# A change to a kernel

A Trainium2 kernel in Tile for eight cores. Each change is traced through the code before it is run; then its result is given, and at the end why.

## The inputs

From the reference program:

~~~python
D_MODEL = 1024
BATCH = 1
SEQ = 128
DEPTH = 1
DEC_BATCH = 1
DEC_SEQ = 1024
PAST_LEN = 128
GRID_W = 64
N_FOURIER_GROUPS = 4
FOURIER_GROUP = D_MODEL // 8
D_FOURIER = N_FOURIER_GROUPS * FOURIER_GROUP
N_HEADS = 8
QK_NOPE = D_MODEL // 16
QK_ROPE = D_MODEL // 32
V_DIM = D_MODEL // 16
Q_RANK = D_MODEL // 4
KV_RANK = D_MODEL // 8
D_ATTN = N_HEADS * V_DIM
ROPE_THETA = 10000.0
EPS = 1e-6
Q_BLOCK = 128
SPLITS = (D_FOURIER, D_FOURIER, Q_RANK, KV_RANK, QK_ROPE, D_ATTN, D_MODEL, D_MODEL)
D_IN = 2 * D_FOURIER + Q_RANK + KV_RANK + QK_ROPE + D_ATTN + 2 * D_MODEL
kernel_name = 'fnet_mla_gated_hybrid_dit_step'
_drawn_inputs = setup_float32
def setup_float32(seed: int = 0) -> dict:
    key = jax.random.key(0)
    ks = jax.random.split(key, 20)
    f32 = jnp.float32
    def nrm(k, shape, scale=1.0):
        return jax.random.normal(k, shape, dtype=f32) * scale
    return {
        'x_prompt': nrm(ks[0], (BATCH, SEQ, D_MODEL)),
        'x_sample': nrm(ks[1], (DEC_BATCH, DEC_SEQ, D_MODEL)),
        'cache_ckv': nrm(ks[2], (DEC_BATCH, DEPTH, PAST_LEN, KV_RANK)),
        'cache_krope': nrm(ks[3], (DEC_BATCH, DEPTH, PAST_LEN, QK_ROPE)),
        'c': nrm(ks[4], (DEC_BATCH, D_MODEL)),
        'c_ctx': nrm(ks[5], (D_MODEL,)),
        'w_ada': nrm(ks[6], (DEPTH, D_MODEL, 3 * D_MODEL), 0.5 * D_MODEL ** -0.5),
        'b_ada': nrm(ks[7], (DEPTH, 3 * D_MODEL), 0.02),
        'w_in': nrm(ks[8], (DEPTH, D_MODEL, D_IN), D_MODEL ** -0.5),
        'q_norm_g': 1.0 + nrm(ks[9], (DEPTH, Q_RANK), 0.02),
        'w_uq': nrm(ks[10], (DEPTH, Q_RANK, N_HEADS * (QK_NOPE + QK_ROPE)), Q_RANK ** -0.5),
        'kv_norm_g': 1.0 + nrm(ks[11], (DEPTH, KV_RANK), 0.02),
        'w_ukv': nrm(ks[12], (DEPTH, KV_RANK, N_HEADS * (QK_NOPE + V_DIM)), KV_RANK ** -0.5),
        'w_f_out': nrm(ks[13], (DEPTH, D_FOURIER, D_MODEL), D_FOURIER ** -0.5),
        'w_a_out': nrm(ks[14], (DEPTH, D_ATTN, D_MODEL), D_ATTN ** -0.5),
        'w_out': nrm(ks[15], (DEPTH, D_MODEL, D_MODEL), D_MODEL ** -0.5),
        'final_norm_g': 1.0 + nrm(ks[16], (D_MODEL,), 0.02),
    }
def setup_float32(seed=0):
    import zlib
    import numpy as np
    out = dict(_drawn_inputs(seed))
    spreads = {}
    factors = {'cache_ckv': 8.0,
     'cache_krope': 8.0,
     'q_norm_g': 8.0,
     'w_uq': 3.951,
     'final_norm_g': 2.857}
    for name, (base, spread) in spreads.items():
        noise = np.random.default_rng([zlib.crc32(name.encode()), seed]).standard_normal(out[name].shape)
        drawn = base * np.exp(spread * noise) if base else spread * noise
        out[name] = __import__('jax').numpy.asarray(drawn.astype(out[name].dtype))
    for name, factor in factors.items():
        out[name] = (out[name] * factor).astype(out[name].dtype)
    return out
def setup_inputs():
    return {k: jnp.asarray(v).astype(jnp.bfloat16) for k, v in setup_float32(0).items()}
~~~

## The kernel

This version passes the check below. Parts that the changes do not touch are left out, as marked.

~~~python
import numpy as np
import concourse.bass as bass
import concourse.tile as tile
from concourse import mybir
from concourse.libnrt import PhysicalAddress
from concourse.kernels.custom_comms.operand import get_peer_info
ALLC = ("core_a", "core_b", "hbm")
G = [list(range(8))]
F32 = mybir.dt.float32
F16 = mybir.dt.float16
BF = mybir.dt.bfloat16
AF = mybir.ActivationFunctionType
ALU = mybir.AluOpType
EPS = 1e-6
QSCALE = 96.0 ** -0.5
def input_shard_spec():
    return {
        "x_prompt": (None, ALLC, None),
        "x_sample": (None, ALLC, None),
        "w_ada": (None, None, ALLC),
        "b_ada": (None, ALLC),
        "w_ukv": (None, None, ("core_a", "core_b")),
    }
def _tables():
    f16 = np.float16
    ident = np.eye(128)
    a = np.arange(128)
    ang = 2 * np.pi * np.outer(a, a) / 128
    blk = np.kron(np.eye(16), np.ones((8, 8)))
    til = np.zeros((128, 128))
    til[0:8] = np.kron(np.ones((1, 16)), np.eye(8))
    for (d, c0, g) in ((0, 8, -1.0), (8, 0, 1.0), (16, 24, -1.0), (24, 16, 1.0)):
        for i in range(8):
            til[96 + c0 + i, d + i] = g
    cst = np.concatenate([ident, np.cos(ang), np.sin(ang), blk, til], 1).astype(f16)
# ... lines 36 to 51 left out
    seq = np.zeros((2, 128, 2, 4, 512), f16)
    pr = np.zeros((2, 128, 2, 64), f16)
# ... lines 54 to 69 left out
def _chip(arm):
    base = arm.logical - arm.logical % 8
    cores = [PhysicalAddress(arm.pa.node_id, arm.pa.rid, pnc) for pnc in range(8)]
    return arm.logical % 8, {q.to_logical() - base: q for q in cores}
def kernel(tc, ins, outs):
# ... lines 75 to 79 left out
    V, A, P, T = nc.vector, nc.scalar, nc.gpsimd, nc.tensor
    from contextlib import ExitStack
    with ExitStack() as st:
        sb = st.enter_context(tc.sbuf_pool(name="sb", bufs=1))
        wk = st.enter_context(tc.sbuf_pool(name="wk", bufs=2))
        pmm = st.enter_context(tc.psum_pool(name="pmm", bufs=2))
        psm = st.enter_context(tc.psum_pool(name="psm", bufs=3))
        pst = st.enter_context(tc.psum_pool(name="pst", bufs=2))
        po = st.enter_context(tc.psum_pool(name="po", bufs=1))
        st.enter_context(tc.manual_schedule())
        def mm(dt=F32, n=512):
            return pmm.tile([128, n], dt, name="mm", tag="mm")
        def m2(dt=F32, n=512):
            return psm.tile([128, n], dt, name="m2", tag="ps")
        def pi(ap):
            return ap.rearrange("q (p i) -> q p i", p=2)
        def ip(ap):
            return ap.rearrange("q (i p) -> q p i", p=2)
        modA = sb.tile([128, 8, 6], F32, name="modA")
        ckvA = sb.tile([128, 8, 144], F16, name="ckvA")
        K = [sb.tile([128, 8, 144], F16, name=f"K{a}") for a in range(2)]
        Kc = [sb.tile([128, 128], F16, name=f"Kc{a}") for a in range(2)]
        Qs = sb.tile([128, 2, 8, 64], F16, name="Qs")
        Qp = sb.tile([128, 2, 8, 8], F16, name="Qp")
        uR = sb.tile([128, 8, 144], BF, name="uR")
        XR = sb.tile([128, 8, 144], BF, name="XR")
        H = sb.tile([128, 2, 8, 160], F16, name="H")
        Mr = sb.tile([128, 8, 144], BF, name="Mr")
        yA = [sb.tile([128, 8, 512], BF, name=f"yA{h}") for h in range(2)]
        yP = sb.tile([128, 8, 128], BF, name="yP")
        hT = H[:, 0]
        cc = st.enter_context(tc.collective(replica_groups=G, shared_outs=[modA[:], ckvA[:], K[0][0:96], K[1][0:96], Qs[0:96], Qp[0:96], uR[:], XR[:], H[:, 1], Mr[:], yA[0][:], yA[1][:], yP[:]], sems=14))
        S = list(cc.sems)
        def gather(out, in_, pat, a2a=False):
            s = S.pop(0)
            inc = cc.remote_dma_broadcast_einops(out, in_, remote_sem=s, **({"rearrange": pat} if a2a else {"repeat": pat}))
            cc.wait_inc(s, inc, acquire=[out])
        def to_peer(out, in_):
            s = S.pop(0)
            for arm in tc.SwitchCoreId([mybir.EngineType.Pool], n=128):
                r, chip = _chip(arm)
                i = get_peer_info(arm.pa, chip[r ^ 1])
                cc.remote_dma(out, in_, remote_sem=s, pid=i.peer_pid, routing_id=i.peer_routing_id, dma_engine_mask=i.peer_dma_mask)
                cc.wait_inc(s, bin(i.peer_dma_mask).count("1"), acquire=[out])
        def to_root(pairs):
            ss_ = [S.pop(0) for _ in pairs]
            for arm in tc.SwitchCoreId([mybir.EngineType.Pool], n=128):
                r, chip = _chip(arm)
                i = get_peer_info(arm.pa, chip[0])
                tot = sum(bin(get_peer_info(q, chip[0]).peer_dma_mask).count("1") for q in chip.values())
                for s, (out, in_) in zip(ss_, pairs):
                    cc.remote_dma(out[:, r, :], in_, remote_sem=s, pid=i.peer_pid, routing_id=i.peer_routing_id, dma_engine_mask=i.peer_dma_mask)
                    if r == 0:
                        cc.wait_inc(s, tot, acquire=[out])
        hist = []
        def sync_dep(a, b):
            tc.add_manual_dep(a.ins, b.ins.name, mybir.DependencyInfo(mybir.DependencyClass.Sync, mybir.DependencyReason.DATA), reason="pace")
        def load(out, in_, lag=2, after=None):
            d = nc.sync.dma_start(out=out, in_=in_)
            if lag and len(hist) >= lag:
                sync_dep(d, hist[-lag])
            if after is not None:
                sync_dep(d, after)
            hist.append(d)
        winv = ins["w_in"][0].rearrange("(k p) n -> p k n", p=128)
        def wtile(name, n, tag=None):
            return sb.tile([128, 8, n], BF, name=name, tag=tag or name)
        def load_w(t, c0, c1, lag=2, after=None):
            for h in range(2):
                load(t[:, 4 * h:4 * h + 4, :], winv[:, 4 * h:4 * h + 4, c0:c1], lag, after)
        xt = sb.tile([128, 1024], BF, name="xt")
        xp = sb.tile([128, 128], BF, name="xp")
        cs = sb.tile([128, 2, 8], BF, name="cs")
        wada = sb.tile([128, 8, 384], BF, name="wada")
        bada = sb.tile([128, 3], BF, name="bada")
        cst = sb.tile([128, 640], F16, name="cst")
        nc.sync.dma_start(out=cs[:, 0, :], in_=ins["c"][0].rearrange("(p k) -> p k", k=8))
        nc.scalar.dma_start(out=cs[:, 1, :], in_=ins["c_ctx"].rearrange("(p k) -> p k", k=8))
        A.preload_act_table_set("natural_log_exp_and_others")
        wadav = ins["w_ada"][0].rearrange("(p k) n -> p k n", k=8)
        nc.sync.dma_start(out=wada[:, 0:4, :], in_=wadav[:, 0:4, :])
        nc.sync.dma_start(out=xt[:], in_=ins["x_sample"][0])
        nc.sync.dma_start(out=wada[:, 4:8, :], in_=wadav[:, 4:8, :])
        nc.sync.dma_start(out=bada[:], in_=ins["b_ada"][0].rearrange("(i m) -> m i", i=3))
        nc.sync.dma_start(out=cst[:], in_=cst_d[:, :])
        nc.sync.dma_start(out=xp[:], in_=ins["x_prompt"][0].rearrange("t (k d) -> (t k) d", k=8))
        ident, dftc = cst[:, 0:128], cst[:, 128:384]
        wlr = wtile("wlr", 416)
        load(wlr[:, 0:4, :], winv[:, 0:4, 1024:1440], 0)
        pid = nc.sync.partition_id()
        par = nc.sync.snap(pid % 2)
        onc = sb.tile([128, 2, 128], BF, name="onc")
        wrm = sb.tile([128, 512], BF, name="wrm")
        epsT = sb.tile([128, 1], F32, name="epsT")
        half = sb.tile([128, 1], F32, name="half")
        ss = sb.tile([128, 2], F32, name="ss")
        nm = sb.tile([128, 2, 5], F16, name="nm")
        Vt = sb.tile([128, 10, 2, 65], BF, name="Vt")
# ... lines 178 to 180 left out
        def warm(n):
            pw_ = po.tile([128, 512], F32, name="pwarm", tag="pr")
            for _ in range(n):
                T.matmul(pw_[:], wrm[:, 0:128], wrm[:], start=True, stop=True)
        warm(10)
        ex = sb.tile([128, 2, 8], F32, name="ex")
# ... lines 187 to 189 left out
        sc16 = sb.tile([128, 8, 2], F16, name="sc16")
# ... lines 191 to 197 left out
        def rows(t, v):
            ap = t[96:97] if v else t[96:128]
            if len(ap.shape) > 2:
                ap = ap.rearrange("p r c -> p (r c)") if len(ap.shape) == 3 else ap.rearrange("p a r c -> p (a r c)")
            P.memset(ap.bitcast(F32), one2 if v else 0.0)
        for t in (Qs, Qp, K[0], Kc[0], K[1], Kc[1]):
            rows(t, 0)
        for t in (K[0], Kc[0], K[1], Kc[1]):
            rows(t, 1)
        junk = sb.tile([128, 1024], BF, name="junk")
        rs = sb.tile([128, 2], F32, name="rs")
        A.activation(junk[:], xt[:], AF.Square, accum_out=ss[:, 0:1])
        A.activation(rs[:, 0:1], ss[:, 0:1], AF.Ln, scale=1.0 / 1024, bias=epsT[:])
        A.activation(rs[:, 0:1], rs[:, 0:1], AF.Exp, scale=-0.5)
        A.activation(junk[:, 0:128], xp[:], AF.Square, accum_out=ss[:, 1:2])
        pa = mm()
        for i in range(3):
            for k in range(8):
                T.matmul(pa[:, 2 * i:2 * i + 2], wada[:, k, i * 128:(i + 1) * 128], sc16[:, k, :], start=(k == 0), stop=(k == 7))
        xh = sb.tile([128, 1024], F16, name="xh")
        xhp = sb.tile([128, 128], F16, name="xhp")
        for h in range(2):
            V.tensor_scalar(xh[:, 512 * h:512 * h + 512], xt[:, 512 * h:512 * h + 512], rs[:, 0:1], None, ALU.mult)
        mods = sb.tile([128, 3, 2], F32, name="mods")
        madd = V.tensor_tensor(mods[:], pa[:, 0:6].rearrange("p (i c) -> p i c", c=2), bada[:].unsqueeze(2).broadcast_to([128, 3, 2]), ALU.add)
        gather(modA[:], mods[:].rearrange("p i c -> p (i c)"), "R p f -> S p R f")
        blk = sb.tile([128, 128], F32, name="blk")
        V.tensor_copy(blk[:], cst[:, 384:512])
        rs_t = sb.tile([128, 145], F32, name="rs_t")
# ... lines 227 to 229 left out
        wuq = sb.tile([128, 2, 8, 96], BF, name="wuq")
        load(wuq[:], ins["w_uq"][0].rearrange("(k p) (h e) -> p k h e", p=128, h=8), 0)
        kg = sb.tile([128, 3], BF, name="kg")
        nc.sync.dma_start(out=kg[:, 0:1], in_=ins["kv_norm_g"][0].rearrange("(k p) -> p k", p=128))
        nc.sync.dma_start(out=kg[:, 1:3], in_=ins["q_norm_g"][0].rearrange("(k p) -> p k", p=128))
        cch = sb.tile([128, 160], BF, name="cch")
        nc.sync.dma_start(out=cch[:, 0:128], in_=ins["cache_ckv"][0, 0])
        nc.sync.dma_start(out=cch[:, 128:160], in_=ins["cache_krope"][0, 0])
        wukv = sb.tile([128, 2, 128], BF, name="wukv")
# ... lines 239 to 242 left out
        wg = [wtile(f"wg{i}", 512) for i in range(2)]
        def load_c(t, c0, step, lag=2):
            off = nc.sync.snap(par * step + c0)
            for h in range(2):
                load(t[:, 4 * h:4 * h + 4, :], winv[:, 4 * h:4 * h + 4, bass.ds(off, 512)], lag)
        load_c(wz, 512, 928)
        tab = sb.tile([128, 4224], F16, name="tab")
        tabv = tab_d[bass.ds(par, 1)].rearrange("a p c -> (a p) c")
        for (c0, c1) in ((0, 2176), (2176, 4224)):
            load(tab[:, c0:c1], tabv[:, c0:c1])
        prt = tab[:, 0:128].rearrange("p (a b) -> p a b", a=2)
        seq = tab[:, 128:4224].rearrange("p (a b c) -> p a b c", a=2, b=4)
        load_c(wg[0], 1952, 1024)
        load_c(wg[1], 2464, 1024, 3)
        wfa = sb.tile([128, 4, 1024], BF, name="wfa")
        def load_fa(name):
            nc.sync.dma_start(out=wfa[:], in_=ins[name][0].rearrange("(k p) n -> p k n", p=128))
        with tc.If(par == 0) as cmp:
            load_fa("w_f_out")
        with cmp.Else():
            load_fa("w_a_out")
        gB = sb.tile([128, 1024], BF, name="gB")
        load(gB[:], ins["final_norm_g"][:].unsqueeze(0).broadcast_to([128, 1024]))
        gP = sb.tile([128, 128], BF, name="gP")
        g8 = sb.tile([8, 128], BF, name="g8")
        load(g8[:], ins["final_norm_g"].rearrange("(k d) -> k d", k=8))
        wo = sb.tile([128, 8, 1024], BF, name="wo")
        wov = ins["w_out"][0].rearrange("(k p) n -> p k n", p=128)
        for h in range(4):
            load(wo[:, 2 * h:2 * h + 2, :], wov[:, 2 * h:2 * h + 2, :], 3)
# ... lines 273 to 280 left out
        pss = pst.tile([128, 512], F32, name="pss", tag="s2")
        T.matmul(pss[:, 0:1], blk[:], ss[:, 1:2], start=True, stop=True)
        A.activation(rs[:, 1:2], pss[:, 0:1], AF.Ln, scale=1.0 / 1024, bias=epsT[:])
        A.activation(rs[:, 1:2], rs[:, 1:2], AF.Exp, scale=-0.5)
        V.tensor_scalar(xhp[:], xp[:], rs[:, 1:2], None, ALU.mult)
        ptp = pst.tile([128, 1024], F16, name="ptp", tag="s2")
        T.transpose(ptp[:, 0:128], xhp[:], ident)
        warm(3)
        mv = modA[:].rearrange("p r (i c) -> p (r i) c", c=2)
        sc1 = sb.tile([128, 8, 2], F32, name="sc1")
        V.tensor_scalar(sc1[:], mv[:, 8:16, :], 1.0, None, ALU.add)
        tpm = sb.tile([128, 8, 16], F32, name="tpm")
        V.tensor_tensor(tpm[:], ptp[:, 0:128].rearrange("q (t k) -> q k t", k=8), sc1[:, :, 1:2].broadcast_to([128, 8, 16]), ALU.mult)
        for kk in range(8):
            pv = pts[kk % 2][:, kk // 2]
# ... lines 296 to 303 left out
        wr = sb.tile([128, 2, 8, 128], BF, name="wr")
        for (d, s, g) in ((96, 72, -1.0), (104, 64, 1.0), (112, 88, -1.0), (120, 80, 1.0)):
            P.tensor_scalar(wr[:, :, :, d:d + 8], wuq[:, :, :, s:s + 8], g, None, ALU.mult)
        kgf = sb.tile([128, 3], F32, name="kgf")
        wkv = sb.tile([128, 2, 2, 64], BF, name="wkv")
        wk_ap = wkv[:, 0].rearrange("c a e -> c (a e)")
        wv_ap = wkv[:, 1].rearrange("c a e -> c (a e)")
        c16 = sb.tile([128, 160], F16, name="c16")
        cT = sb.tile([128, 128], F16, name="cT")
        pl = m2()
# ... lines 314 to 319 left out
        sq = sb.tile([128, 432], BF, name="sq")
        A.activation(sq[:], pl[:, 0:432], AF.Square)
        krs = sb.tile([32, 144], F16, name="krs")
        kr0 = sb.tile([128, 144], F16, name="kr0")
        kt1 = sb.tile([32, 144], F32, name="kt1")
        kt2 = sb.tile([32, 144], F32, name="kt2")
# ... lines 326 to 328 left out
        uS = sb.tile([128, 4, 2, 144], BF, name="uS")
        def u_part(h):
            pu = mm()
            for t in range(2):
                g = 2 * h + t
                for k in range(8):
                    T.matmul(pu[:, t * 144:(t + 1) * 144], wu[:, k, g * 128:(g + 1) * 128], hT[:, k, 0:144], start=(k == 0), stop=(k == 7))
            return pu
        def u_evac(h, pu):
            A.copy(uS[:, 2 * h:2 * h + 2, 0, :], pu[:, 0:288].rearrange("p (a c) -> p a c", a=2))
            P.tensor_copy(uS[:, 2 * h:2 * h + 2, 1, :], uS[:, 2 * h:2 * h + 2, 0, :])
        pn = pst.tile([128, 512], F32, name="pn", tag="s2")
        warm(1)
        pr_ = pst.tile([128, 512], F32, name="pr_", tag="s2")
# ... lines 343 to 346 left out
        rl = sb.tile([128, 288], F32, name="rl")
        A.activation(rl[:], pn[:, 0:288], AF.Ln, bias=epsT[:])
        A.activation(rl[:], rl[:], AF.Exp, scale=-0.5)
        V.tensor_tensor(kt1[:], pk[96:128, 0:144], rope[0:32, :], ALU.mult)
        V.tensor_tensor(kt2[:], pr_[0:32, 0:144], rope[32:64, :], ALU.mult)
        V.tensor_tensor(krs[:], kt1[:], kt2[:], ALU.add)
        warm(2)
        ckvn = sb.tile([128, 144], F16, name="ckvn")
        cqn = sb.tile([128, 2, 144], F16, name="cqn")
        V.scalar_tensor_tensor(ckvn[:], pl[:, 0:144], kgf[:, 0:1], rl[:, 0:144], ALU.mult, ALU.mult)
        for t in range(2):
            V.scalar_tensor_tensor(cqn[:, t, :], pl[:, 144 * (t + 1):144 * (t + 2)], kgf[:, t + 1:t + 2], rl[:, 144:288], ALU.mult, ALU.mult)
        gather(ckvA[:], ckvn[:], "R q c -> S q R c")
        gather(K[0][64:96], krs[:], "R q c -> S q R c")
# ... lines 361 to 363 left out
        qs = sb.tile([96, 8, 2, 64], F16, name="qs")
        qsp = sb.tile([96, 8, 2, 8], F16, name="qsp")
        def sp(ap):
            return ap[:, :, 0:128].rearrange("q a (p i) -> q a p i", p=2)
        def prm(ap):
            return ap[:, :, 128:144].rearrange("q a (p i) -> q a p i", p=2)
        pqs = []
        for j in range(4):
            pq = mm() if j == 0 else (pst.tile([128, 512], F32, name="pq", tag="s2") if j < 3 else m2())
# ... lines 373 to 376 left out
        qts = [sb.tile([128, 2, 144], F16, name=f"qt{j}") for j in range(4)]
        qt2 = [sb.tile([96, 2, 144], F16, name=f"qu{j}") for j in range(4)]
        def q_mult(j):
            V.tensor_tensor(qts[j][64:128], pqs[j][64:128], rope[64:128, :].unsqueeze(1).broadcast_to([64, 2, 144]), ALU.mult)
        def q_rest(j):
            qo = qs[:, 2 * j:2 * j + 2].rearrange("q p a i -> q a p i")
            qpo = qsp[:, 2 * j:2 * j + 2].rearrange("q p a i -> q a p i")
            A.activation(qo[0:64], sp(pqs[j][0:64]), AF.Copy, scale=QSCALE)
            A.activation(qpo[0:64], prm(pqs[j][0:64]), AF.Copy, scale=QSCALE)
            V.tensor_copy(qt2[j][64:96], qts[j][96:128])
            P.tensor_tensor(qo[64:96], sp(qts[j][64:96]), sp(qt2[j][64:96]), ALU.add)
            P.tensor_tensor(qpo[64:96], prm(qts[j][64:96]), prm(qt2[j][64:96]), ALU.add)
        q_mult(0)
        for j in range(4):
# ... lines 391 to 395 left out
        pc = pst.tile([128, 256], F16, name="pc", tag="s2")
# ... lines 397 to 413 left out
        cp = sb.tile([128, 8, 8, 2], F16, name="cp")
        kp = [sb.tile([128, 8, 8, 2], F16, name=f"kp{a}") for a in range(2)]
# ... lines 416 to 423 left out
        for n in range(0, 10, 4):
            pvv = m2()
            m = min(4, 10 - n)
            for t in range(m):
                T.matmul(pvv[:, t * 128:(t + 1) * 128], vs[n + t], wv_ap, start=True, stop=True)
            (V.tensor_copy if n == 4 else A.copy)(Vt[:, n:n + m, :, 0:64], pvv[:, 0:m * 128].rearrange("p (t a e) -> p t a e", t=m, a=2))
        A.preload_act_table_set("exp_and_others")
        gateE = sb.tile([128, 8, 144], F32, name="gateE")
        P.tensor_scalar(gateE[:, :, 0:128], mv[:, 16:24, 0:1].broadcast_to([128, 8, 128]), 0.5, None, ALU.mult)
        P.tensor_scalar(gateE[:, :, 128:144], mv[:, 16:24, 1:2].broadcast_to([128, 8, 16]), 0.5, None, ALU.mult)
        sz = sb.tile([128, 4, 2, 144], BF, name="sz")
        tg = sb.tile([128, 8, 2, 144], F16, name="tg")
        hx = [H[:, :, k, 0:144] for k in range(8)]
        def fillers():
            for g in range(4):
# ... lines 439 to 441 left out
                tz = wk.tile([128, 288], F32, name="tz")
                A.activation(tz[:], pz[:, 0:288], AF.Tanh, scale=0.5)
                zc = wk.tile([128, 288], BF, name="zc")
# ... lines 445 to 454 left out
        fl = fillers()
        def fill(n=1):
            for _ in range(n):
                next(fl, None)
        fill(2)
        Xs = sb.tile([128, 8, 144], BF, name="Xs")
        Xv = Xs[:].rearrange("c (i b) (o t) -> c i b o t", b=2, o=2)
        on = sb.tile([128, 4, 2, 64], F16, name="on")
        onp = sb.tile([64, 2, 64], F16, name="onp")
        QA = [Qs[:, a].rearrange("q r i -> q (r i)") for a in range(2)]
        QP = [Qp[:, a].rearrange("q r i -> q (r i)") for a in range(2)]
        mxs = sb.tile([128, 2, 4, 3], F32, name="mxs")
        KP = [kp[a][:].rearrange("c r i p -> c (r i p)") for a in range(2)]
        UN = [(a, f) for a in range(2) for f in range(2)]
        AX = mybir.AxisListType.X
        def max_step(u, s):
            a, f = UN[u]
            ps = m2()
            if s == 0:
                for t in range(2):
                    q0 = (2 * f + t) * 128
                    T.matmul(ps[:, t * 128:(t + 1) * 128], QA[a][:, q0:q0 + 128], Kc[a][:], start=True, stop=True)
                if f == 0:
                    T.matmul(ps[0:64, 256:384], QP[a][:], KP[a], start=True, stop=True)
                V.tensor_reduce(mxs[:, a, 2 * f:2 * f + 2, 2:3], ps[:, 0:256].rearrange("p (t k) -> p t k", t=2), AX, ALU.max)
                if f == 0:
                    V.tensor_reduce(nm[0:64, a, 4:5], ps[0:64, 256:384], AX, ALU.max, negate=True)
            else:
                t, n = 2 * f + (s - 1) // 2, (s - 1) % 2
                T.matmul(ps[:], QA[a][:, t * 128:(t + 1) * 128], K[a][:, 4 * n:4 * n + 4, 0:128], start=True, stop=True)
                V.tensor_reduce(mxs[:, a, t, n:n + 1], ps[:], AX, ALU.max)
                if s == 4:
                    V.tensor_reduce(nm[:, a, 2 * f:2 * f + 2], mxs[:, a, 2 * f:2 * f + 2, :], AX, ALU.max, negate=True)
        def row(u):
            a, f = UN[u]
            prow = m2(F16, 384)
            for t in range(2):
                T.transpose(prow[0:1, t * 128:(t + 1) * 128], nm[:, a, 2 * f + t:2 * f + t + 1], ident)
            if f == 0:
                T.transpose(prow[0:1, 256:384], nm[:, a, 4:5], ident)
            A.copy(QA[a][96:97, 256 * f:256 * f + 256], prow[0:1, 0:256])
            if f == 0:
                A.copy(QP[a][96:97], prow[0:1, 256:320])
        pov = [None, None]
        pes = {}
        def s_step(u, s):
            a, f = UN[u]
            if f == 0 and s == 0:
                pov[a] = po.tile([128, 5, 65], F32, name="pov", tag="pr")
            pe = wk.tile([128, 512], BF, name="pe", bufs=4)
            s2 = pst.tile([128, 512], F32, name="s2", tag="s2")
# ... lines 506 to 517 left out
        def p_v(u, s):
            a, f = UN[u]
            pe = pes.pop((u, s))
            for j in range(2 if s < 4 else 1):
                kt = 2 * s + j
                for t in range(2):
                    T.matmul(pov[a][:, 2 * f + t, :], pe[:, 256 * j + t * 128:256 * j + (t + 1) * 128], Vt[:, kt, a, :], start=(u % 2 == 0 and kt == 0 and t == 0), stop=(kt == 8), skip_group_check=True)
            if s == 4 and f == 0:
                T.matmul(pov[a][0:64, 4, :], pe[:, 256:320], Vt[:, 9, a, :], start=False, stop=True, skip_group_check=True)
        def norm_o(a):
            rc = wk.tile([128, 5], F32, name="rc")
            p_ = pov[a]
            V.reciprocal(rc[:, 0:4].unsqueeze(2), p_[:, 0:4, 64:65])
            V.reciprocal(rc[0:64, 4:5], p_[0:64, 4, 64:65])
            V.scalar_tensor_tensor(on[:, :, a, :], p_[:, 0:4, 0:64], 0.5, rc[:, 0:4].unsqueeze(2).broadcast_to([128, 4, 64]), ALU.mult, ALU.mult)
            V.tensor_scalar(onp[:, a, :], p_[0:64, 4, 0:64], rc[0:64, 4:5], 0.5, ALU.mult, ALU.mult)
        uc = sb.tile([128, 4, 128], F16, name="uc")
        up = sb.tile([128, 8, 8, 2], F16, name="up")
# ... lines 536 to 538 left out
        ud = sb.tile([128, 5, 256], F16, name="ud")
        def dft_c(n, m):
            pd = mm()
            for t in range(m):
                l = uc[:, n + t] if n + t < 4 else up[:].rearrange("c r i p -> c (r i p)")
                T.matmul(pd[:, t * 256:(t + 1) * 256], l, dftc, start=True, stop=True)
            V.tensor_copy(ud[:, n:n + m, :], pd[:, 0:m * 256].rearrange("p (t f) -> p t f", t=m))
        steps = [(u, s) for u in range(4) for s in range(5)]
        EX, LAG, PV = {}, 7, 2
        for i in range(20 + LAG + PV):
# ... lines 549 to 552 left out
            else:
                fill()
            if 1 <= i < 6 and i % 2:
                fill()
            if i - 6 in (0, 5, 10, 15):
                row((i - 6) // 5)
# ... lines 559 to 565 left out
        pf = m2()
        for cs2 in range(2):
            for r in range(4):
                T.matmul(pf[:], ud[:, r, cs2 * 128:(cs2 + 1) * 128], seq[:, cs2, r, :], start=(cs2 == 0 and r == 0), stop=(cs2 == 1 and r == 3))
        A.activation(Xv[:, :, 0, :, 0:64], pf[:].rearrange("c (i o t) -> c i o t", i=4, o=2), AF.Copy, scale=0.5 / float(np.sqrt(1024 * 128.0)))
        pfp = m2()
        for cs2 in range(2):
            T.matmul(pfp[:, 0:64], ud[:, 4, cs2 * 128:(cs2 + 1) * 128], prt[:, cs2, :], start=(cs2 == 0), stop=(cs2 == 1))
        A.activation(Xv[:, :, 0, :, 64:72], pfp[:, 0:64].rearrange("c (i o t) -> c i o t", i=4, o=2), AF.Copy, scale=0.5 / 128.0)
        pA = m2(F16, 576)
        for t in range(4):
            T.transpose(pA[:, t * 128:(t + 1) * 128], on[:, t].rearrange("q a e -> q (a e)"), ident)
        T.transpose(pA[:, 512:576], onp[:].rearrange("q a e -> q (a e)"), ident[0:64, 0:64])
        pAs = pA[:, 0:512].rearrange("c (i o t) -> c i o t", i=4, o=2)
        pAp = pA[:, 512:576].rearrange("c (i o t) -> c i o t", i=4, o=2)
        for o in range(2):
            V.tensor_copy(Xv[:, :, 1, o, 0:64], pAs[:, :, 1 - o, :])
            V.tensor_copy(Xv[:, :, 1, o, 64:72], pAp[:, :, 1 - o, :])
        gather(XR[:], Xs[:], "R c S i -> S c R i", a2a=True)
        fill(100)
        pgp = mm()
        T.matmul(pgp[:, 0:128], cst[0:8, 512:640], g8[:], start=True, stop=True)
        A.copy(gP[:], pgp[:, 0:128])
        pso = m2(F16, 256)
        T.transpose(pso[:, 0:128], cp[:].rearrange("c r i p -> c (r i p)"), ident)
        T.transpose(pso[:, 128:160], kp[0][64:96].rearrange("c r i p -> c (r i p)"), ident[64:96, 64:96])
        sto = sb.tile([128, 160], BF, name="sto")
        V.tensor_copy(sto[:], pso[:, 0:160])
        nc.sync.dma_start(out=outs[2][0, 0], in_=sto[:, 0:128])
        nc.sync.dma_start(out=outs[3][0, 0], in_=sto[:, 128:160])
        Xm = sb.tile([128, 4, 2, 144], BF, name="Xm")
        M = sb.tile([128, 2, 8, 144], BF, name="M")
        mg = sb.tile([128, 8, 144], BF, name="mg")
        for o in range(2):
            for c0, n, t0 in ((0, 64, 0), (128, 8, 64)):
                V.tensor_tensor(Xm[:, :, o, c0:c0 + 2 * n].rearrange("c g (p i) -> c g p i", p=2),
                                XR[:, :, o * 72 + t0:o * 72 + t0 + n].rearrange("c (g p) i -> c g p i", p=2),
                                sz[:, :, o, c0:c0 + 2 * n].rearrange("c g (p i) -> c g p i", p=2), ALU.mult)
        for n in range(8):
            py = mm()
            for k in range(4):
                T.matmul(py[:, 0:288], wfa[:, k, n * 128:(n + 1) * 128], Xm[:, k].rearrange("c o t -> c (o t)"), start=(k == 0), stop=(k == 3))
            V.scalar_tensor_tensor(M[:, :, n, :], tg[:, n], 1.0, py[:, 0:288].rearrange("p (o c) -> p o c", o=2), ALU.add, ALU.mult)
            if n % 4 == 3:
                to_peer(Mr[:, n - 3:n + 1], M[:, 1, n - 3:n + 1])
        for h in range(2):
            V.tensor_tensor(mg[:, 4 * h:4 * h + 4], M[:, 0, 4 * h:4 * h + 4], Mr[:, 4 * h:4 * h + 4], ALU.add)
        oT = sb.tile([128, 8, 128], F16, name="oT")
        oP = sb.tile([128, 16, 8], F16, name="oP")
        po1 = pst.tile([128, 1024], F16, name="po1", tag="s2")
        tt = sb.tile([128, 1024], F32, name="tt")
        tg2 = sb.tile([128, 1024], F32, name="tg2")
        s3 = sb.tile([128, 4], F32, name="s3")
        r3 = sb.tile([128, 2], F32, name="r3")
        r4 = sb.tile([128, 2], F32, name="r4")
        def o_fin(j, n0, m):
            c0, c1 = n0 * 128, (n0 + m) * 128
            for k in range(n0, n0 + m):
                T.transpose(po1[:, k * 128:(k + 1) * 128], oT[:, k, :], ident)
            V.tensor_tensor(tt[:, c0:c1], po1[:, c0:c1], xt[:, c0:c1], ALU.add)
            A.activation(junk[:, c0:c1], tt[:, c0:c1], AF.Square, accum_out=s3[:, j:j + 1])
            P.tensor_tensor(tg2[:, c0:c1], tt[:, c0:c1], gB[:, c0:c1], ALU.mult)
        GR = ((0, 3), (3, 3), (6, 2))
        pws = [mm(), mm(), m2()]
        for h in range(2):
            for pw, (n0, m) in zip(pws, GR):
                for t in range(m):
                    for k in range(4 * h, 4 * h + 4):
                        T.matmul(pw[:, t * 144:(t + 1) * 144], wo[:, k, (n0 + t) * 128:(n0 + t + 1) * 128], mg[:, k, :], start=(k == 0 and t == 0), stop=(k == 7), skip_group_check=True)
        prev = None
        for j, (n0, m) in enumerate(GR):
            pw = pws[j]
            if prev:
                o_fin(*prev)
            pwv = pw[:, 0:m * 144].rearrange("q (g c) -> q g c", g=m)
            V.tensor_tensor(oT[:, n0:n0 + m].rearrange("q g (i p) -> q g p i", p=2), pwv[:, :, 0:128].rearrange("q g (p i) -> q g p i", p=2),
                            gateE[:, n0:n0 + m, 0:128].rearrange("q g (p i) -> q g p i", p=2), ALU.mult)
            V.tensor_tensor(oP[:, :, n0:n0 + m].rearrange("q (i p) g -> q g p i", p=2), pwv[:, :, 128:144].rearrange("q g (p i) -> q g p i", p=2),
                            gateE[:, n0:n0 + m, 128:144].rearrange("q g (p i) -> q g p i", p=2), ALU.mult)
            prev = (j, n0, m)
        o_fin(*prev)
        po2 = pst.tile([128, 1024], F16, name="po2", tag="s2")
        T.transpose(po2[:, 0:128], oP[:].rearrange("q t k -> q (t k)"), ident)
        ttp = sb.tile([128, 128], F32, name="ttp")
        V.tensor_reduce(r3[:, 0:1], s3[:, 0:3], mybir.AxisListType.X, ALU.add)
        V.tensor_tensor(ttp[:], po2[:, 0:128], xp[:], ALU.add)
        P.tensor_scalar(r3[:, 0:1], r3[:, 0:1], 1.0 / 1024, EPS, ALU.mult, ALU.add)
        P.tensor_tensor(r4[:, 0:1], r3[:, 0:1], half[:], ALU.pow)
        A.activation(junk[:, 0:128], ttp[:], AF.Square, accum_out=s3[:, 3:4])
        ps3 = psm.tile([128, 512], F32, name="ps3", tag="ps")
        T.matmul(ps3[:, 0:1], blk[:], s3[:, 3:4], start=True, stop=True)
        ys = [sb.tile([128, 512], BF, name=f"ys{h}") for h in range(2)]
        V.tensor_scalar(ys[0][:], tg2[:, 0:512], r4[:, 0:1], None, ALU.mult)
        A.activation(ys[1][:], tg2[:, 512:1024], AF.Copy, scale=r4[:, 0:1])
        V.tensor_scalar(r3[:, 1:2], ps3[:, 0:1], 1.0 / 1024, EPS, ALU.mult, ALU.add)
        P.tensor_tensor(r4[:, 1:2], r3[:, 1:2], half[:], ALU.pow)
        yp = sb.tile([128, 128], BF, name="yp")
        V.scalar_tensor_tensor(yp[:], ttp[:], r4[:, 1:2], gP[:], ALU.mult, ALU.mult)
        to_root([(yA[0][:], ys[0][:]), (yA[1][:], ys[1][:]), (yP[:], yp[:])])
        o1 = outs[1][0].rearrange("(r t) d -> t r d", r=8)
        with tc.If(pid == 0):
            nc.sync.dma_start(out=o1[:, :, 0:512], in_=yA[0][:])
            nc.sync.dma_start(out=o1[:, :, 512:1024], in_=yA[1][:])
            nc.sync.dma_start(out=outs[0][0].rearrange("(r t) (k d) -> (t k) r d", r=8, k=8), in_=yP[:])
~~~

## The check

Each version is built for the chip and then run in the instruction-level simulator with its race detector on. The run must end, and the outputs must be finite and agree with the reference within bounds. A version can fail by a data race, a semaphore race, a deadlock, NaN or inf, wrong values, a read of memory that it has not written, or a refusal by the build. The simulator fills memory that was never written with NaN and refuses most reads of bytes that still belong to an earlier tile. Tile gives a tile its slot at its first write; tiles of one tag take their slots in the order in which the code first writes them, while other ready work may be reordered; a deadlock over slots is found when the kernel is built.

## Change 1, to the kernel above

~~~diff
--- before.py
+++ after.py
@@ -105,10 +105,10 @@
         XR = sb.tile([128, 8, 144], BF, name="XR")
         H = sb.tile([128, 2, 8, 160], F16, name="H")
         Mr = sb.tile([128, 8, 144], BF, name="Mr")
-        yA = [sb.tile([128, 8, 512], BF, name=f"yA{h}") for h in range(2)]
+        yA = [sb.tile([128, 8, 256], BF, name=f"yA{h}") for h in range(4)]
         yP = sb.tile([128, 8, 128], BF, name="yP")
         hT = H[:, 0]
-        cc = st.enter_context(tc.collective(replica_groups=G, shared_outs=[modA[:], ckvA[:], K[0][0:96], K[1][0:96], Qs[0:96], Qp[0:96], uR[:], XR[:], H[:, 1], Mr[:], yA[0][:], yA[1][:], yP[:]], sems=14))
+        cc = st.enter_context(tc.collective(replica_groups=G, shared_outs=[modA[:], ckvA[:], K[0][0:96], K[1][0:96], Qs[0:96], Qp[0:96], uR[:], XR[:], H[:, 1], Mr[:], *[t[:] for t in yA], yP[:]], sems=16))
         S = list(cc.sems)
         def gather(out, in_, pat, a2a=False):
             s = S.pop(0)
@@ -158,11 +158,11 @@
         A.preload_act_table_set("natural_log_exp_and_others")
         wadav = ins["w_ada"][0].rearrange("(p k) n -> p k n", k=8)
         nc.sync.dma_start(out=wada[:, 0:4, :], in_=wadav[:, 0:4, :])
+        nc.sync.dma_start(out=xp[:], in_=ins["x_prompt"][0].rearrange("t (k d) -> (t k) d", k=8))
         nc.sync.dma_start(out=xt[:], in_=ins["x_sample"][0])
         nc.sync.dma_start(out=wada[:, 4:8, :], in_=wadav[:, 4:8, :])
         nc.sync.dma_start(out=bada[:], in_=ins["b_ada"][0].rearrange("(i m) -> m i", i=3))
         nc.sync.dma_start(out=cst[:], in_=cst_d[:, :])
-        nc.sync.dma_start(out=xp[:], in_=ins["x_prompt"][0].rearrange("t (k d) -> (t k) d", k=8))
         ident, dftc = cst[:, 0:128], cst[:, 128:384]
         wlr = wtile("wlr", 416)
         load(wlr[:, 0:4, :], winv[:, 0:4, 1024:1440], 0)
@@ -206,14 +206,19 @@
             rows(t, 1)
         junk = sb.tile([128, 1024], BF, name="junk")
         rs = sb.tile([128, 2], F32, name="rs")
+        A.activation(junk[:, 0:128], xp[:], AF.Square, accum_out=ss[:, 1:2])
         A.activation(junk[:], xt[:], AF.Square, accum_out=ss[:, 0:1])
         A.activation(rs[:, 0:1], ss[:, 0:1], AF.Ln, scale=1.0 / 1024, bias=epsT[:])
         A.activation(rs[:, 0:1], rs[:, 0:1], AF.Exp, scale=-0.5)
-        A.activation(junk[:, 0:128], xp[:], AF.Square, accum_out=ss[:, 1:2])
         pa = mm()
-        for i in range(3):
-            for k in range(8):
-                T.matmul(pa[:, 2 * i:2 * i + 2], wada[:, k, i * 128:(i + 1) * 128], sc16[:, k, :], start=(k == 0), stop=(k == 7))
+        for kh in range(2):
+            for i in range(3):
+                for k in range(4 * kh, 4 * kh + 4):
+                    T.matmul(pa[:, 2 * i:2 * i + 2], wada[:, k, i * 128:(i + 1) * 128], sc16[:, k, :], start=(k == 0 and i == 0), stop=(k == 7), skip_group_check=True)
+            if kh == 0:
+                warm(2)
+        blk = sb.tile([128, 128], F32, name="blk")
+        V.tensor_copy(blk[:], cst[:, 384:512])
         xh = sb.tile([128, 1024], F16, name="xh")
         xhp = sb.tile([128, 128], F16, name="xhp")
         for h in range(2):
@@ -221,8 +226,6 @@
         mods = sb.tile([128, 3, 2], F32, name="mods")
         madd = V.tensor_tensor(mods[:], pa[:, 0:6].rearrange("p (i c) -> p i c", c=2), bada[:].unsqueeze(2).broadcast_to([128, 3, 2]), ALU.add)
         gather(modA[:], mods[:].rearrange("p i c -> p (i c)"), "R p f -> S p R f")
-        blk = sb.tile([128, 128], F32, name="blk")
-        V.tensor_copy(blk[:], cst[:, 384:512])
         rs_t = sb.tile([128, 145], F32, name="rs_t")
         load(wlr[:, 4:8, :], winv[:, 4:8, 1024:1440], 0, madd)
         load(rs_t[:], rs_d[bass.ds(pid, 1)].rearrange("a p c -> (a p) c"), 0)
@@ -284,8 +287,9 @@
         A.activation(rs[:, 1:2], rs[:, 1:2], AF.Exp, scale=-0.5)
         V.tensor_scalar(xhp[:], xp[:], rs[:, 1:2], None, ALU.mult)
         ptp = pst.tile([128, 1024], F16, name="ptp", tag="s2")
+        warm(1)
         T.transpose(ptp[:, 0:128], xhp[:], ident)
-        warm(3)
+        warm(2)
         mv = modA[:].rearrange("p r (i c) -> p (r i) c", c=2)
         sc1 = sb.tile([128, 8, 2], F32, name="sc1")
         V.tensor_scalar(sc1[:], mv[:, 8:16, :], 1.0, None, ALU.add)
@@ -353,9 +357,9 @@
         warm(2)
         ckvn = sb.tile([128, 144], F16, name="ckvn")
         cqn = sb.tile([128, 2, 144], F16, name="cqn")
-        V.scalar_tensor_tensor(ckvn[:], pl[:, 0:144], kgf[:, 0:1], rl[:, 0:144], ALU.mult, ALU.mult)
         for t in range(2):
             V.scalar_tensor_tensor(cqn[:, t, :], pl[:, 144 * (t + 1):144 * (t + 2)], kgf[:, t + 1:t + 2], rl[:, 144:288], ALU.mult, ALU.mult)
+        V.scalar_tensor_tensor(ckvn[:], pl[:, 0:144], kgf[:, 0:1], rl[:, 0:144], ALU.mult, ALU.mult)
         gather(ckvA[:], ckvn[:], "R q c -> S q R c")
         gather(K[0][64:96], krs[:], "R q c -> S q R c")
         gather(K[1][64:96], krs[:], "R q c -> S q R c")
@@ -383,8 +387,8 @@
             qpo = qsp[:, 2 * j:2 * j + 2].rearrange("q p a i -> q a p i")
             A.activation(qo[0:64], sp(pqs[j][0:64]), AF.Copy, scale=QSCALE)
             A.activation(qpo[0:64], prm(pqs[j][0:64]), AF.Copy, scale=QSCALE)
-            V.tensor_copy(qt2[j][64:96], qts[j][96:128])
-            P.tensor_tensor(qo[64:96], sp(qts[j][64:96]), sp(qt2[j][64:96]), ALU.add)
+            A.copy(qt2[j][64:96], qts[j][96:128])
+            V.tensor_tensor(qo[64:96], sp(qts[j][64:96]), sp(qt2[j][64:96]), ALU.add)
             P.tensor_tensor(qpo[64:96], prm(qts[j][64:96]), prm(qt2[j][64:96]), ALU.add)
         q_mult(0)
         for j in range(4):
@@ -428,9 +432,9 @@
                 T.matmul(pvv[:, t * 128:(t + 1) * 128], vs[n + t], wv_ap, start=True, stop=True)
             (V.tensor_copy if n == 4 else A.copy)(Vt[:, n:n + m, :, 0:64], pvv[:, 0:m * 128].rearrange("p (t a e) -> p t a e", t=m, a=2))
         A.preload_act_table_set("exp_and_others")
-        gateE = sb.tile([128, 8, 144], F32, name="gateE")
-        P.tensor_scalar(gateE[:, :, 0:128], mv[:, 16:24, 0:1].broadcast_to([128, 8, 128]), 0.5, None, ALU.mult)
-        P.tensor_scalar(gateE[:, :, 128:144], mv[:, 16:24, 1:2].broadcast_to([128, 8, 16]), 0.5, None, ALU.mult)
+        gBc = sb.tile([128, 8, 128], F16, name="gBc")
+        gPc = sb.tile([128, 8], F32, name="gPc")
+        gRow = sb.tile([128, 1024], F16, name="gRow")
         sz = sb.tile([128, 4, 2, 144], BF, name="sz")
         tg = sb.tile([128, 8, 2, 144], F16, name="tg")
         hx = [H[:, :, k, 0:144] for k in range(8)]
@@ -543,6 +547,29 @@
                 l = uc[:, n + t] if n + t < 4 else up[:].rearrange("c r i p -> c (r i p)")
                 T.matmul(pd[:, t * 256:(t + 1) * 256], l, dftc, start=True, stop=True)
             V.tensor_copy(ud[:, n:n + m, :], pd[:, 0:m * 256].rearrange("p (t f) -> p t f", t=m))
+        P.tensor_scalar(gBc[:], mv[:, 16:24, 0:1].broadcast_to([128, 8, 128]), 0.5, None, ALU.mult)
+        P.tensor_scalar(gPc[:], mv[:, 16:24, 1], 0.5, None, ALU.mult)
+        def g_row(h):
+            pg = mm()
+            for k in range(4):
+                T.matmul(pg[:, k * 128:(k + 1) * 128], gBc[:, 4 * h + k, :], ident, start=True, stop=True)
+            A.copy(gRow[:, 512 * h:512 * h + 512], pg[:])
+        wog = sb.tile([128, 8, 1024], BF, name="wog")
+        def w_gate(k):
+            V.tensor_tensor(wog[:, k, :], wo[:, k, :], gRow[:], ALU.mult)
+        scl = 0.5 / float(np.sqrt(1024 * 128.0))
+        pfs = []
+        def pf_part(cs2):
+            if cs2 == 0:
+                pfs.append(mm())
+            for r in range(4):
+                T.matmul(pfs[0][:], ud[:, r, cs2 * 128:(cs2 + 1) * 128], seq[:, cs2, r, :], start=(cs2 == 0 and r == 0), stop=(cs2 == 1 and r == 3))
+        def pf_out():
+            A.activation(Xv[:, :, 0, :, 0:64], pfs[0][:].rearrange("c (i o t) -> c i o t", i=4, o=2), AF.Copy, scale=scl)
+            pfp = mm()
+            for cs2 in range(2):
+                T.matmul(pfp[:, 0:64], ud[:, 4, cs2 * 128:(cs2 + 1) * 128], prt[:, cs2, :], start=(cs2 == 0), stop=(cs2 == 1))
+            A.activation(Xv[:, :, 0, :, 64:72], pfp[:, 0:64].rearrange("c (i o t) -> c i o t", i=4, o=2), AF.Copy, scale=0.5 / 128.0)
         steps = [(u, s) for u in range(4) for s in range(5)]
         EX, LAG, PV = {}, 7, 2
         for i in range(20 + LAG + PV):
@@ -550,8 +577,12 @@
                 max_step(*steps[i])
             elif i < 23:
                 dft_c(*((0, 2), (2, 2), (4, 1))[i - 20])
-            else:
+            elif i in (23, 27):
                 fill()
+            elif i in (24, 25):
+                pf_part(i - 24)
+            elif i == 26:
+                pf_out()
             if 1 <= i < 6 and i % 2:
                 fill()
             if i - 6 in (0, 5, 10, 15):
@@ -563,15 +594,7 @@
                 if i - LAG - PV == 9:
                     norm_o(0)
         norm_o(1)
-        pf = m2()
-        for cs2 in range(2):
-            for r in range(4):
-                T.matmul(pf[:], ud[:, r, cs2 * 128:(cs2 + 1) * 128], seq[:, cs2, r, :], start=(cs2 == 0 and r == 0), stop=(cs2 == 1 and r == 3))
-        A.activation(Xv[:, :, 0, :, 0:64], pf[:].rearrange("c (i o t) -> c i o t", i=4, o=2), AF.Copy, scale=0.5 / float(np.sqrt(1024 * 128.0)))
-        pfp = m2()
-        for cs2 in range(2):
-            T.matmul(pfp[:, 0:64], ud[:, 4, cs2 * 128:(cs2 + 1) * 128], prt[:, cs2, :], start=(cs2 == 0), stop=(cs2 == 1))
-        A.activation(Xv[:, :, 0, :, 64:72], pfp[:, 0:64].rearrange("c (i o t) -> c i o t", i=4, o=2), AF.Copy, scale=0.5 / 128.0)
+        fill(1)
         pA = m2(F16, 576)
         for t in range(4):
             T.transpose(pA[:, t * 128:(t + 1) * 128], on[:, t].rearrange("q a e -> q (a e)"), ident)
@@ -582,10 +605,6 @@
             V.tensor_copy(Xv[:, :, 1, o, 0:64], pAs[:, :, 1 - o, :])
             V.tensor_copy(Xv[:, :, 1, o, 64:72], pAp[:, :, 1 - o, :])
         gather(XR[:], Xs[:], "R c S i -> S c R i", a2a=True)
-        fill(100)
-        pgp = mm()
-        T.matmul(pgp[:, 0:128], cst[0:8, 512:640], g8[:], start=True, stop=True)
-        A.copy(gP[:], pgp[:, 0:128])
         pso = m2(F16, 256)
         T.transpose(pso[:, 0:128], cp[:].rearrange("c r i p -> c (r i p)"), ident)
         T.transpose(pso[:, 128:160], kp[0][64:96].rearrange("c r i p -> c (r i p)"), ident[64:96, 64:96])
@@ -593,9 +612,26 @@
         V.tensor_copy(sto[:], pso[:, 0:160])
         nc.sync.dma_start(out=outs[2][0, 0], in_=sto[:, 0:128])
         nc.sync.dma_start(out=outs[3][0, 0], in_=sto[:, 128:160])
+        for h in range(2):
+            g_row(h)
+        fill(100)
+        pgp = mm()
+        T.matmul(pgp[:, 0:128], cst[0:8, 512:640], g8[:], start=True, stop=True)
+        A.copy(gP[:], pgp[:, 0:128])
+        pws = [m2(), m2()]
+        for h in range(2):
+            T.matmul(pws[h][:], ident, xt[:, 512 * h:512 * h + 512], start=True, stop=False)
+        for k in range(4):
+            w_gate(k)
         Xm = sb.tile([128, 4, 2, 144], BF, name="Xm")
         M = sb.tile([128, 2, 8, 144], BF, name="M")
-        mg = sb.tile([128, 8, 144], BF, name="mg")
+        mg = sb.tile([128, 8, 128], BF, name="mg")
+        mgp = sb.tile([128, 8, 16], BF, name="mgp")
+        def mg_add(k):
+            V.tensor_tensor(mg[:, k:k + 2].rearrange("c k (i p) -> c k p i", p=2), M[:, 0, k:k + 2, 0:128].rearrange("c k (p i) -> c k p i", p=2),
+                            Mr[:, k:k + 2, 0:128].rearrange("c k (p i) -> c k p i", p=2), ALU.add)
+        def mgp_add(k):
+            P.tensor_tensor(mgp[:, k:k + 4], M[:, 0, k:k + 4, 128:144], Mr[:, k:k + 4, 128:144], ALU.add)
         for o in range(2):
             for c0, n, t0 in ((0, 64, 0), (128, 8, 64)):
                 V.tensor_tensor(Xm[:, :, o, c0:c0 + 2 * n].rearrange("c g (p i) -> c g p i", p=2),
@@ -608,62 +644,57 @@
             V.scalar_tensor_tensor(M[:, :, n, :], tg[:, n], 1.0, py[:, 0:288].rearrange("p (o c) -> p o c", o=2), ALU.add, ALU.mult)
             if n % 4 == 3:
                 to_peer(Mr[:, n - 3:n + 1], M[:, 1, n - 3:n + 1])
-        for h in range(2):
-            V.tensor_tensor(mg[:, 4 * h:4 * h + 4], M[:, 0, 4 * h:4 * h + 4], Mr[:, 4 * h:4 * h + 4], ALU.add)
-        oT = sb.tile([128, 8, 128], F16, name="oT")
+            if n % 2:
+                w_gate(4 + n // 2)
+            if n == 6:
+                mg_add(0)
+                mg_add(2)
+        mgp_add(0)
+        mg_add(4)
+        mg_add(6)
+        mgp_add(4)
         oP = sb.tile([128, 16, 8], F16, name="oP")
-        po1 = pst.tile([128, 1024], F16, name="po1", tag="s2")
-        tt = sb.tile([128, 1024], F32, name="tt")
-        tg2 = sb.tile([128, 1024], F32, name="tg2")
         s3 = sb.tile([128, 4], F32, name="s3")
-        r3 = sb.tile([128, 2], F32, name="r3")
-        r4 = sb.tile([128, 2], F32, name="r4")
-        def o_fin(j, n0, m):
-            c0, c1 = n0 * 128, (n0 + m) * 128
-            for k in range(n0, n0 + m):
-                T.transpose(po1[:, k * 128:(k + 1) * 128], oT[:, k, :], ident)
-            V.tensor_tensor(tt[:, c0:c1], po1[:, c0:c1], xt[:, c0:c1], ALU.add)
-            A.activation(junk[:, c0:c1], tt[:, c0:c1], AF.Square, accum_out=s3[:, j:j + 1])
-            P.tensor_tensor(tg2[:, c0:c1], tt[:, c0:c1], gB[:, c0:c1], ALU.mult)
-        GR = ((0, 3), (3, 3), (6, 2))
-        pws = [mm(), mm(), m2()]
-        for h in range(2):
-            for pw, (n0, m) in zip(pws, GR):
-                for t in range(m):
-                    for k in range(4 * h, 4 * h + 4):
-                        T.matmul(pw[:, t * 144:(t + 1) * 144], wo[:, k, (n0 + t) * 128:(n0 + t + 1) * 128], mg[:, k, :], start=(k == 0 and t == 0), stop=(k == 7), skip_group_check=True)
-        prev = None
-        for j, (n0, m) in enumerate(GR):
-            pw = pws[j]
-            if prev:
-                o_fin(*prev)
-            pwv = pw[:, 0:m * 144].rearrange("q (g c) -> q g c", g=m)
-            V.tensor_tensor(oT[:, n0:n0 + m].rearrange("q g (i p) -> q g p i", p=2), pwv[:, :, 0:128].rearrange("q g (p i) -> q g p i", p=2),
-                            gateE[:, n0:n0 + m, 0:128].rearrange("q g (p i) -> q g p i", p=2), ALU.mult)
-            V.tensor_tensor(oP[:, :, n0:n0 + m].rearrange("q (i p) g -> q g p i", p=2), pwv[:, :, 128:144].rearrange("q g (p i) -> q g p i", p=2),
-                            gateE[:, n0:n0 + m, 128:144].rearrange("q g (p i) -> q g p i", p=2), ALU.mult)
-            prev = (j, n0, m)
-        o_fin(*prev)
+        r3 = sb.tile([128, 4], F32, name="r3")
+        pp = po.tile([128, 8, 16], F32, name="pp", tag="pr")
+        def w_main(kh):
+            for h in range(2):
+                for k in range(4 * kh, 4 * kh + 4):
+                    T.matmul(pws[h][:], mg[:, k, :], wog[:, k, 512 * h:512 * h + 512], start=False, stop=(k == 7))
+        def w_prompt(kh):
+            for n in range(8):
+                for k in range(4 * kh, 4 * kh + 4):
+                    T.matmul(pp[:, n, :], wo[:, k, n * 128:(n + 1) * 128], mgp[:, k, :], start=(k == 0 and n == 0), stop=(k == 7), skip_group_check=True)
+        w_main(0)
+        w_prompt(0)
+        w_main(1)
+        w_prompt(1)
+        A.activation(junk[:, 0:512], pws[0][:], AF.Square, accum_out=s3[:, 0:1])
+        P.tensor_scalar(r3[:, 0:1], s3[:, 0:1], 1.0 / 1024, EPS, ALU.mult, ALU.add)
+        A.activation(junk[:, 512:1024], pws[1][:], AF.Square, accum_out=s3[:, 1:2])
+        P.tensor_scalar(r3[:, 1:2], s3[:, 1:2], 1.0 / 1024, r3[:, 0:1], ALU.mult, ALU.add)
+        P.tensor_tensor(r3[:, 1:2], r3[:, 1:2], half[:], ALU.pow)
+        ys = [sb.tile([128, 256], BF, name=f"ys{h}") for h in range(4)]
+        for h in range(4):
+            c0 = 256 * (h % 2)
+            V.scalar_tensor_tensor(ys[h][:], pws[h // 2][:, c0:c0 + 256], r3[:, 1:2], gB[:, 256 * h:256 * h + 256], ALU.mult, ALU.mult)
+        to_root([(yA[h][:], ys[h][:]) for h in range(4)])
+        V.tensor_tensor(oP[:].rearrange("q (i p) n -> q n p i", p=2), pp[:].rearrange("q n (p i) -> q n p i", p=2),
+                        gPc[:].unsqueeze(2).unsqueeze(3).broadcast_to([128, 8, 2, 8]), ALU.mult)
         po2 = pst.tile([128, 1024], F16, name="po2", tag="s2")
         T.transpose(po2[:, 0:128], oP[:].rearrange("q t k -> q (t k)"), ident)
         ttp = sb.tile([128, 128], F32, name="ttp")
-        V.tensor_reduce(r3[:, 0:1], s3[:, 0:3], mybir.AxisListType.X, ALU.add)
         V.tensor_tensor(ttp[:], po2[:, 0:128], xp[:], ALU.add)
-        P.tensor_scalar(r3[:, 0:1], r3[:, 0:1], 1.0 / 1024, EPS, ALU.mult, ALU.add)
-        P.tensor_tensor(r4[:, 0:1], r3[:, 0:1], half[:], ALU.pow)
         A.activation(junk[:, 0:128], ttp[:], AF.Square, accum_out=s3[:, 3:4])
-        ps3 = psm.tile([128, 512], F32, name="ps3", tag="ps")
+        ps3 = pst.tile([128, 512], F32, name="ps3", tag="s2")
         T.matmul(ps3[:, 0:1], blk[:], s3[:, 3:4], start=True, stop=True)
-        ys = [sb.tile([128, 512], BF, name=f"ys{h}") for h in range(2)]
-        V.tensor_scalar(ys[0][:], tg2[:, 0:512], r4[:, 0:1], None, ALU.mult)
-        A.activation(ys[1][:], tg2[:, 512:1024], AF.Copy, scale=r4[:, 0:1])
-        V.tensor_scalar(r3[:, 1:2], ps3[:, 0:1], 1.0 / 1024, EPS, ALU.mult, ALU.add)
-        P.tensor_tensor(r4[:, 1:2], r3[:, 1:2], half[:], ALU.pow)
+        V.tensor_scalar(r3[:, 2:3], ps3[:, 0:1], 1.0 / 1024, EPS, ALU.mult, ALU.add)
+        P.tensor_tensor(r3[:, 3:4], r3[:, 2:3], half[:], ALU.pow)
         yp = sb.tile([128, 128], BF, name="yp")
-        V.scalar_tensor_tensor(yp[:], ttp[:], r4[:, 1:2], gP[:], ALU.mult, ALU.mult)
-        to_root([(yA[0][:], ys[0][:]), (yA[1][:], ys[1][:]), (yP[:], yp[:])])
+        V.scalar_tensor_tensor(yp[:], ttp[:], r3[:, 3:4], gP[:], ALU.mult, ALU.mult)
+        to_root([(yP[:], yp[:])])
         o1 = outs[1][0].rearrange("(r t) d -> t r d", r=8)
         with tc.If(pid == 0):
-            nc.sync.dma_start(out=o1[:, :, 0:512], in_=yA[0][:])
-            nc.sync.dma_start(out=o1[:, :, 512:1024], in_=yA[1][:])
+            for h in range(4):
+                nc.sync.dma_start(out=o1[:, :, 256 * h:256 * h + 256], in_=yA[h][:])
             nc.sync.dma_start(out=outs[0][0].rearrange("(r t) (k d) -> (t k) r d", r=8, k=8), in_=yP[:])
~~~

### Trace

1. The diff, hunk by hunk.
 - `yA` becomes four [128,8,256] tiles; `shared_outs` follows; `sems` 14 to 16.
 - The `xp` load and its Square move earlier.
 - `pa` is filled in two k halves with one `start`; `blk` is filled earlier.
 - `warm` calls shift around `ptp`; `cqn` is written before `ckvn`.
 - `q_rest`: one copy moves to ScalarE, one add to VectorE.
 - `gateE` gives way to `gBc`, `gPc`, `gRow`, and `wog` holds the gated `wo`.
 - The sequence DFT moves into the loop at i = 24 to 26, in tag "mm".
 - `fill(100)` moves below `pso`; `pws` takes two "ps" slots, seeded with `xt`.
 - `mg` splits into `mg` and `mgp`; the tail loses `oT`, `po1`, `tt`, `tg2`, and uses `pp` (tag "pr") and `ps3` (tag "s2").
 - `to_root` is called twice, with 4 + 1 pairs.

2. Are 16 semaphores the right count? Shared outputs filled once each by gathers: modA, ckvA, K[0], K[1], Qs, Qp, uR, XR (8; the calls for Qs, Qp and uR are not printed). `to_peer` runs once for H, in a line not printed, and at n = 3 and n = 7 (3). `to_root` formerly took 3, giving 14, which agrees with the old constant. It now takes 5, giving 16.

3. Does `pa` keep its sums with one `start`? The first matmul (kh=0, i=0, k=0) clears the whole bank's bits. Columns 2:4 at i=1, k=0 then find clear bits and overwrite; kh=1 finds set bits and adds. The Trainium skill's PSUM page states this idiom for disjoint columns of one bank. `warm(2)` writes tag "pr", another bank. `mods` reads after k = 7.

4. Early reads. `xp` is loaded before its Square, and `ss[:, 1:2]` is complete before `pss`. `blk` is copied from `cst`, whose load precedes it. `junk` is written only by ScalarE. The `cqn`/`ckvn` swap keeps each producer ahead of its gather.

5. `A.copy(qt2[j][64:96], qts[j][96:128])` moves data by 32 partitions between 32-aligned starts. The following `V.tensor_tensor(qo[64:96], ...)` has two SBUF inputs, both starting at partition 64, so it raises no mixed-quadrant hazard. GpSimd still reads `qt2` after ScalarE wrote it, a dependency Tile tracks.

6. Does `gRow` hold the right gate? With `lhsT = gBc[:, k, :]` and `rhs = ident`, out[m, n] = gBc[n, k, m] = 0.5·gate[128k+n], on every row m. Four `start` matmuls share a bank, but none accumulates afterwards. `gBc` is written before the loop and read after it. `w_gate(k)` runs for k = 0..3, then at n = 1, 3, 5, 7 for 4, 5, 6, 7: all eight rows precede `w_main`.

7. The DFT. At i = 20, 21, 22 `dft_c` fills `ud` 0:2, 2:4, 4:5. At 24 a "mm" slot is taken and four matmuls run; at 25 four more, ending with `stop`; at 26 `pf_out` reads it and takes `pfp`. No printed "mm" request falls between its parts. Fill at 23 precedes and at 27 follows. Fillers are partly left out, but they are exhausted by `fill(100)` before `sz` and `tg` are read.

8. Can `pws` starve tag "ps" (3 slots)? `pA` and `pso` are evacuated by VectorE copies. `pws` takes two slots after `fill(100)`, and no later line calls `m2()`, since `ps3` moved to "s2". `py` uses "mm". `pp` needs the only "pr" slot, freed by `norm_o(1)`. No slot cycle shows.

9. `pws` values: `ident.T @ xt` seeds the row-major residual, then `start=False` matmuls add `mg[:, k, :].T @ wog[:, k, ...]`. Bits are set by the seed matmul, so they add. Token order: `mg_add` writes `(i p)` from a `(p i)` source, matching `xt` as the old `oT` rearrange did. `mgp` stays `(p i)`, and the `oP` write converts it.

10. `mg_add(0)` and `mg_add(2)` at n = 6 read Mr 0:4, sent at n = 3. Does VectorE waiting there block the peer? The peer's first send needs only its own n ≤ 3, so no cycle. `mg_add(4)`, `mg_add(6)` and `mgp_add(4)` follow the second acquire.

11. `pp`: only k=0, n=0 has `start`; the other seven column groups overwrite on clear bits and add at kh = 1. It occupies 512 bytes of one bank. `oP` operands all have shape [128,8,2,8]. `gPc` is fp32 in SBUF.

12. Normalisation: r3[0] = s0/1024 + EPS, r3[1] = s1/1024 + r3[0], then pow. GpSimd touches only SBUF here. `ys` has one PSUM input, `pws`, and `gB` from SBUF. Is `r3` read as a scalar before the pow? `V.scalar_tensor_tensor` follows it and Tile orders that.

13. Does the split `to_root` stall? Core 0's Pool waits for four semaphores, each fed by sends that do not depend on core 0's prompt tail. Then the prompt `pow` runs and the fifth pair follows. The four output DMAs cover 4 × 256 = 1024 columns.

14. SBUF space. Added: gBc 2048, gPc 32, gRow 2048, wog 16384, mg 2048, mgp 256 = 22816. Removed: gateE 4608, oT 2048, tt 4096, tg2 4096, old mg 2304 = 17152. Growth is 5664 bytes. The printed tiles, with `wk`, come to about 197968 after the change. `wu` and `wz`, at 8192 each, would bring 214352 against 212992 as a rough limit (about 208 KiB), if each has a slot of its own. Their `wtile` lines are left out, and `wtile` has a `tag` argument that no printed call uses, so sharing is possible and the total cannot be closed.

15. Weighing. Ordering, bits, slots, semaphores and layouts all close on printed lines. The riskiest new access is the accumulation in `pws` held across the whole tail, closed by the seed's `start=True` and the absence of later `m2()` calls. The remaining doubt is space: a build refusal is the leading alternative, but it depends on unseen tags. The forecast is a narrow pass.

Verdict before the run: it passes the check (chance of passing: 54 in 100).

### Result

The version was refused by the build.

~~~text
ValueError: Not enough space for pool "wk" with 7.4375 kb per partition, max_allocated=0 in MemoryType.SB. There was 5.65625 kb per partition left
Pool allocated at kernel.py:94
~~~

## Trying a fix

Step 14 found it: pool "wk" needs 7.4375 kb, 5.65625 kb remain, 1824 bytes short, after the change's growth in `sb`. The repair must save that; `gRow` (2048 bytes) can reuse `wada`'s slot, whose printed reads end with `pa`.

~~~diff
--- before.py
+++ after.py
@@ -435,5 +435,5 @@
         gBc = sb.tile([128, 8, 128], F16, name="gBc")
         gPc = sb.tile([128, 8], F32, name="gPc")
-        gRow = sb.tile([128, 1024], F16, name="gRow")
+        gRow = sb.tile([128, 1024], F16, name="gRow", tag="wada")
         sz = sb.tile([128, 4, 2, 144], BF, name="sz")
         tg = sb.tile([128, 8, 2, 144], F16, name="tg")
~~~

The slot keeps the 6144 bytes of `wada`, so `sb` shrinks by 2048 and 224 bytes stay free. `gRow` is first written by `A.copy` in `g_row`, long after the `pa` matmuls, so its wait for the old tile cannot close a cycle. A left-out user of that tag is unlikely, since `wu` and `wz` with own slots account for the total. A second fault in the rewritten tail, never run so far, is the main risk. Chance of passing: 77 in 100.

The patched version passed the check.

The run confirms that 2048 bytes saved in `sb` suffice; it gives no count of what stays free, and the patched version was not run on a chip. The patch cures the fault and gives up no part of the change. The added wait, on the `pa` matmuls, is long met when `g_row` runs. That no left-out tile uses tag "wada" was inferred from the space total. `gB` in that slot instead is another place.

## Why change 1 failed

The message shows the rule at work: all SBUF pools open at once must fit in one partition together. Within a pool, tiles of one tag share slots sized to the largest of them. Before the change the same lines were protected by spare room: net growth is 22816 − 17184 = 5632 bytes, so the earlier kernel had 3808 bytes to spare.

On a chip. The build refuses this version, so no program exists and nothing reaches a chip.

The trace in hindsight. Step 14 went wrong at its close. It had the sum above the limit, "214352 against 212992", and set it aside because "sharing is possible". Every printed `wtile` call takes its own name as tag, and `u_part` and `load_c(wz, 512, 928)` show that `wu` and `wz` need 512 columns each. An overflow on the plain reading should have led the forecast.

Its numbers also need correcting. Growth is 5632, since the removed `r4` was forgotten. With 32-byte padding the printed tiles and `wk` come to 198272; with `wu` and `wz` 214656, which is about 1,800 over. The shortfall of 1824 leaves little or nothing for unprinted tiles.

Step 13 is false where "Core 0's Pool waits for four semaphores": `wait_inc` as called here only declares the counts, and only the later output DMAs that read `yA`, and the end of the kernel, wait for them. Its conclusion of no stall stands.

To carry over. When a change adds or enlarges SBUF tiles, such as a second, scaled copy of a weight beside the original, add up all the pools open at once, with padding and each pool's buffer counts. If the plain reading of the tags exceeds the limit, forecast the refusal rather than assume unseen sharing.
